# A change to a kernel

A Trainium2 kernel in raw Bass. Each change is traced through the code before it is run; then its result is given, and at the end why.

## The inputs

From the reference program:

~~~python
D_MODEL = 1024
BATCH = 1
SEQ = 256
DEPTH = 1
N_FOX_HEADS = 8
FOX_HEAD_DIM = 64
FOX_WIDTH = N_FOX_HEADS * FOX_HEAD_DIM
N_DIFF_HEADS = 4
DIFF_QK_DIM = 64
DIFF_V_DIM = 2 * DIFF_QK_DIM
DIFF_QK_WIDTH = N_DIFF_HEADS * 2 * DIFF_QK_DIM
DIFF_WIDTH = N_DIFF_HEADS * DIFF_V_DIM
MIX_WIDTH = FOX_WIDTH + DIFF_WIDTH
IN_SIZES = (FOX_WIDTH, FOX_WIDTH, FOX_WIDTH, N_FOX_HEADS,
            DIFF_QK_WIDTH, DIFF_QK_WIDTH, DIFF_WIDTH)
IN_WIDTH = sum(IN_SIZES)
IN_SPLITS = tuple(int(v) for v in np.cumsum(IN_SIZES)[:-1])
ROPE_THETA = 500000.0
ROPE_DIM = DIFF_QK_DIM // 4
D_FF = 2816
FFN_RESIDUAL_WEIGHT = 0.5
Q_BLOCK = 128
RMS_EPS = 1e-6
HG_HEADS = 8
HG_DK = 128
HG_DV = 128
HG_WIDTH = HG_HEADS * HG_DK
HG_CHUNK = 64
AT_HEADS = 8
AT_DH = 128
AT_WIDTH = AT_HEADS * AT_DH
MOBA_BLOCK = 256
MOBA_TOPK = 3
Q_CHUNK = 16
REL_BUCKETS = 32
REL_MAX_DIST = 128
D_FF_2 = -(-8 * D_MODEL // (3 * 256)) * 256
N_BRANCH = 2
NORM_EPS = 1e-6
IN_COLS = sum(IN_SIZES_2)
def setup_inputs(seed=0):
    out = dict(first_inputs(seed))
    for name, value in second_inputs(seed + 1).items():
        if name != "x":
            out[name + "_2"] = value
    return out
def setup_inputs(seed=0):
    import zlib
    import numpy as np
    out = dict(_drawn_inputs(seed))
    spreads = {}
    factors = {'ffn1_post_g': 3.858,
     'mix_post_g': 3.547,
     'fox_forget_b': 8.0,
     'diff_lambda_q1': 8.0,
     'diff_subln_g': 4.626,
     'ffn2_pre_g': 5.476,
     'ffn2_post_g': 7.928,
     'attn_norm_g_2': 5.625,
     'hg_out_norm_g_2': 8.0,
     'q_norm_g_2': 8.0,
     'k_norm_g_2': 8.0,
     'rel_bias_table_2': 5.003,
     'ffn_norm_g_2': 5.363}
    for name, (base, spread) in spreads.items():
        noise = np.random.default_rng([zlib.crc32(name.encode()), seed]).standard_normal(out[name].shape)
        drawn = base * np.exp(spread * noise) if base else spread * noise
        out[name] = __import__('jax').numpy.asarray(drawn.astype(out[name].dtype))
    for name, factor in factors.items():
        out[name] = (out[name] * factor).astype(out[name].dtype)
    return out
~~~

## The kernel

This version passes the check below. Parts that the changes do not touch are left out, as marked.

~~~python
from contextlib import ExitStack
import numpy as np
import concourse.bass as bass
from concourse import mybir
F32 = mybir.dt.float32
F32R = mybir.dt.float32r
BF16 = mybir.dt.bfloat16
U8 = mybir.dt.uint8
ALU = mybir.AluOpType
ACT = mybir.ActivationFunctionType
AX = mybir.AxisListType.X
P = 128
S = 256
TT = S // P
# ... lines 15 to 19 left out
BLK = 512
# ... lines 21 to 31 left out
TOEP = 384
# ... lines 33 to 35 left out
HQ, HF, HI, HG, AQ, AK, AV, G0, G1 = (1024 * n for n in range(9))
# ... lines 37 to 42 left out
N_WIN2 = N_FFN2 + FFN_PIECES
N_WHG = N_WIN2 + 36
N_WAT = N_WHG + 4
N_WOUT2 = N_WAT + 4
N_FFN3 = N_WOUT2 + 4
N_END = N_FFN3 + FFN_PIECES
T_FFN1, T_WIN, T_WOUT, T_FFN2, T_WIN2, T_WHG, T_WAT, T_WOUT2, T_FFN3 = range(9)
TURN_AFTER = {T_WOUT: N_WOUT, T_WAT: N_WHG, T_WOUT2: N_WAT}
# ... lines 51 to 58 stand in the diff
DIFF_FROM, DIFF_LEAD, DIFF_BEHIND = 12, (4, 2), (6, 1, 2)
FOX_LEAD = (3, 3)
FOX_BEHIND = {4: (1, 2), 5: (1, 2), 6: (1, 1), 7: (0, 0)}
# ... lines 62 to 69 stand in the diff
    c = np.zeros((P, C_END), np.float32)
    row, col = np.arange(P)[:, None], np.arange(P)[None, :]
    c[:, C_ID:C_ID + P] = row == col
    c[:, C_TRI:C_TRI + P] = row <= col
    c[:, C_ONES:C_ONES + P] = 1.0
    c[:, C_MASK:C_MASK + P] = np.where(col > row, MASKED, 0.0)
    inv = np.float32(ROPE_THETA) ** (-np.arange(0, 16, 2, dtype=np.float32) / np.float32(16))
    ang = np.arange(S, dtype=np.float32)[:, None] * inv[None, :].astype(np.float32)
# ... lines 78 to 88 stand in the diff
    large = exact + (np.log(nf / exact) / np.log(REL_MAX_DIST / exact) * (REL_BUCKETS - exact)).astype(np.int32)
    bucket = np.where(dist < exact, dist, np.minimum(large, REL_BUCKETS - 1))
    hot = (np.arange(REL_BUCKETS)[:, None] == bucket[None, :]).astype(np.float32)
    return c, lv, hot
def per(ap, m):
    n = ap.shape[1]
    return ap.rearrange("p (k o) -> p k o", o=1).to_broadcast([ap.shape[0], n, m])
def build(nc, x_d, wg_d, wu_d, wd_d, win_d, wout_d, win2_d, whg_d, wat_d, wout2_d,
          fixed_d, rows_d, post_d, rel_d, level_d, hot_d, out_d, row_d, skew_d):
    with ExitStack() as ctx:
        def sb(name, shape, dt=F32):
            return ctx.enter_context(nc.sbuf_tensor(name, shape, dt))
        def sem(name):
            return ctx.enter_context(nc.semaphore(name))
        level = sb("level", [P, N_RADIX, QN], U8)
# ... lines 104 to 116 left out
        with nc.sbuf_tensor("proj_rounded", [P, TT, PROJ], F32R) as proj_rounded:
            pass
        proj = sb("proj", [P, TT, PROJ])
# ... lines 120 to 122 left out
        with nc.sbuf_tensor("hg_attn", [P, 3, 8, P], F32) as attnT:
            pass
        q_sb = sb("att_q", [P, 2, S])
        k_sb = sb("att_k", [P, 2, S])
        e_sb = sb("att_e", [P, 2, 3 * P])
        pT_sb = sb("att_pT", [P, 2, 3 * P])
        dec_sb = sb("att_dec", [P, 2, 3 * P])
# ... lines 130 to 135 stand in the diff
        fgw_split = sb("fgw_split", [P, KT, 2, 8], F32R)
        rows = sb("rows", [P, R_END])
        rel = sb("rel", [REL_BUCKETS, 8])
        mhalf = sb("mhalf", [P, 32])
        lf = sb("lf", [P, 5, TT, 8])
# ... lines 141 to 149 left out
        acc = ctx.enter_context(nc.psum_tensor("acc", [P, TT, 2, BLK], F32))
        gu = ctx.enter_context(nc.psum_tensor("gu", [P, TT, BLK], F32))
        tp = ctx.enter_context(nc.psum_tensor("tp", [P, 2, BLK], F32))
        def block_banks(g):
            b = g - 6
            if b < 6:
                return [gu, acc[:, 0, :, :], acc[:, 1, :, :], acc[:, 0, :, :], tp, acc[:, 0, :, :]][g] if b < 0 else \
                    [gu, acc[:, 0, :, :], acc[:, 1, :, :]][b % 3]
            return [gu, tp][b % 2] if b < 14 else [acc[:, 0, :, :], tp][b % 2]
        FORMER = {3: 1, 5: 3, 9: 6, 10: 7, 11: 8, 12: 9, 14: 12, 15: 13, 16: 14, 17: 15, 18: 16, 19: 17, 21: 19, 22: 20, 23: 21}
        def right_of(ap, m):
            return ap.rearrange("p (b two m) -> p b two m", two=2, m=m)[:, :, 1, :]
        def heads(ap, n):
            return ap.rearrange("p (h n) -> p h n", h=n)
        x_in = [sem(f"x_in{i}") for i in range(2 * TT)]
        part_in = [sem(f"part_in{i}") for i in range(4)]
        tile_turned, tile_hi, tile_lo = sem("tile_turned"), sem("tile_hi"), sem("tile_lo")
        part_hi, part_lo, warm_ready, fixed_in = sem("part_hi"), sem("part_lo"), sem("warm_ready"), sem("fixed_in")
        head_in, bias_parts_in, tail_in = sem("head_in"), sem("bias_parts_in"), sem("tail_in")
        raw_in = [sem(f"raw_in{s}") for s in range(RING)]
        hi_ready, lo_ready, piece_used = sem("hi_ready"), sem("lo_ready"), sem("piece_used")
        row_product, row_copied, row_padded = sem("row_product"), sem("row_copied"), sem("row_padded")
        row_out, rows_spread, bias_in, post_in = sem("row_out"), sem("rows_spread"), sem("bias_in"), sem("post_in")
        dve_setup, act_setup = sem("dve_setup"), sem("act_setup")
        src_ready, turn_full, turn_scaled = sem("src_ready"), sem("turn_full"), sem("turn_scaled")
        act_hi_ready, act_lo_ready = sem("act_hi_ready"), sem("act_lo_ready")
        row_sums, head_squares, head_sums = sem("row_sums"), sem("head_squares"), sem("head_sums")
        rstd_ready, pool_step, dve_step = sem("rstd_ready"), sem("pool_step"), sem("dve_step")
        post_gained = sem("post_gained")
        sil_ready, h_ready, hT_full = sem("sil_ready"), sem("h_ready"), sem("hT_full")
        hT_hi_ready, hT_lo_ready = sem("hT_hi_ready"), sem("hT_lo_ready")
        block_full, gate_sum, up_sum = sem("block_full"), sem("gate_sum"), sem("up_sum")
        gate_scaled, sil_scaled, rstd_turned, rstd_row = (
            sem("gate_scaled"), sem("sil_scaled"), sem("rstd_turned"), sem("rstd_row"))
        acc_bank, gu_first, x_half, post_mean = sem("acc_bank"), sem("gu_first"), sem("x_half"), sem("post_mean")
        evac_a, evac_d = sem("evac_a"), sem("evac_d")
        gate_rows, gate_copied = sem("gate_rows"), sem("gate_copied")
        gate_product, gate_abs, gate_log = sem("gate_product"), sem("gate_abs"), sem("gate_log")
        log_f_ready, decay_sum, aug_ready, aug_out, aug_in = (
            sem("log_f_ready"), sem("decay_sum"), sem("aug_ready"), sem("aug_out"), sem("aug_in"))
        lb_in, lb_exp, lam_in, lam_exp = sem("lb_in"), sem("lb_exp"), sem("lam_in"), sem("lam_exp")
        roped, moba_normed = sem("roped"), sem("moba_normed")
        qkT_full, qT_ready, kT_ready = sem("qkT_full"), sem("qT_ready"), sem("kT_ready")
        scores_done, logits_ready = sem("scores_done"), sem("logits_ready")
        max_found, nmax_ready, exp_done = sem("max_found"), sem("nmax_ready"), sem("exp_done")
# ... lines 195 to 201 stand in the diff
            sem("hg_y"), sem("hg_y0"), sem("hg_built"), sem("hg_spread"), sem("hg_wide"))
        hg_cross, hg_o, hg_gate, hg_out = sem("hg_cross"), sem("hg_o"), sem("hg_gate"), sem("hg_out")
        merge_gates, merged = sem("merge_gates"), sem("merged")
        out_in, last_part = sem("out_in"), sem("last_part")
        EXTRA = {}
# ... lines 207 to 226 left out
        turned = acc[:, 1, :, :]
# ... lines 228 to 239 left out
        def late_both(p):
            return gu[:, :, 0:S] if pair(p)[0] == 1 else heads(late(p), 2)
        def early_both(p):
            return gu[:, :, S:S + P] if pair(p)[0] == 1 else heads(early(p), 2)
# ... lines 244 to 249 left out
        def wout_banks(b):
            return (acc[:, 0, :, :], tp)[b]
        def total(m, t, b):
            return wout_banks(b)[:, t, :] if m == 1 else acc[:, t, b, :]
# ... lines 254 to 284 left out
        def first_gain(i, a):
            at = G_TURN + 4 * FILLS[T_FFN1][i][1] + a
            return cols[:, at:at + 1]
        def scaled_n(f):
            return f - 1
        def turned_place(u, t, h):
            if u in (T_WHG, T_WOUT2):
                return [heads(proj_rounded[:, t, col + h * BLK:col + (h + 1) * BLK], 4) for col in (HF, HG)]
# ... lines 293 to 296 left out
        gate, row = tmp[:, 0, :].rearrange("p (a n) -> p a n", a=2), tmp[:, 1, 0:S]
        turned_rstd, turned_hid = acc[:, 1, 0, 0:S], acc[:, 1, 1, :].rearrange("p (a n) -> p a n", a=2)
        def turn_n(u):
            return 4 * u
        POST = 58
# ... lines 302 to 311 left out
        def norm_n(name, t=0):
            return [(m, a) for m, a, *_ in norms].index((name, t)) + 1
# ... lines 314 to 322 left out
        def head_n(name, t=0):
            return [(m, a) for m, a, *_ in norms if m[:2] != "pr" and m[:2] != "po"].index((name, t)) + 1
# ... lines 325 to 331 left out
        def block_decay(r, t):
            if r == 0:
                return xs[:, t, :]
            at = 512 * t + (None, 0, 384, 480)[r]
            return post[:, at:at + (D >> 2 * r)]
        def to_block_end(r, t):
            if r == 0:
                return tmp[:, t, :]
# ... lines 340 to 350 stand in the diff
                if k >= RING:
                    sp.wait_ge(lo_ready, k - RING + 1 + 3 * r)
                for dst, src in parts:
                    sp.dma_start(dst, src).then_inc(raw_in[k % RING], 16)
            def gate_up(f, k, r, c, j):
# ... lines 356 to 405 left out
            def wide(w, k, r, col, j):
# ... lines 407 to 417 left out
            def post_gain(m):
# ... lines 419 to 422 left out
                sp.dma_start(post[:, :], post_d[m:m + 1, :].to_broadcast([P, D])).then_inc(post_in, 16)
# ... lines 424 to 439 left out
            for t in range(TT):
                for b in range(2):
                    for c in range(2 if t and b else 1):
                        sp.wait_ge(x_half, bank_n(4, t, b) + c)
                        at = slice(b * BLK + c * S, b * BLK + (c + 1) * S) if t and b else slice(b * BLK, (b + 1) * BLK)
                        sp.dma_start(out_d[t * P:(t + 1) * P, at], x[:, t, at]).then_inc(out_in, 16)
            sp.wait_ge(out_in, 16 * (2 * TT + 1))
        @block.tensor
        def _(pe):
# ... lines 449 to 466 left out
            def wide(k, r, banks, j):
                half(k, r, banks, j, 0)
                half(k, r, banks, j, 1)
            def block_half(n0, g0, h, tiles=range(4)):
                g = g0 + h // 4
                if h % 4 == 0 and tiles[0] == 0 and g in FORMER:
                    pe.wait_ge(evac_a, FORMER[g] + 1)
                    pe.wait_ge(evac_d, FORMER[g] + 1)
                half(n0 + h // 2, 0, block_banks(g), h // 2 % 2, h % 2, tiles=tiles)
# ... lines 476 to 571 left out
            def ffn(f, n0, u_next):
# ... lines 573 to 612 left out
                def last_down(k, t):
# ... lines 614 to 616 left out
                    for b in range(2):
                        if t and b and u_next is None:
                            for c in range(2):
                                at = slice(b * BLK + c * S, b * BLK + (c + 1) * S)
# ... lines 621 to 676 left out
            def scores(p):
# ... lines 678 to 690 left out
                if kind == 1:
                    at = [slice(64 * h, 64 * h + 64) for h in range(2)]
# ... lines 693 to 747 left out
            def diff_and_fox():
# ... lines 749 to 754 left out
                def products(n):
                    for _ in range(n):
                        t, a = units.pop(0)
# ... lines 758 to 799 left out
            def q_at(t, h):
                return proj[:, t, HQ + h * P:HQ + (h + 1) * P]
            def k_at(t, h):
                return proj[:, t, HF + h * P:HF + (h + 1) * P]
            def hg_turn(t):
                if t:
                    pe.wait_ge(hg_sig, t)
                    pe.wait_ge(hg_q0, t)
                for n, col in enumerate((HF, HQ)):
                    for h in range(8):
                        mm = pe.transpose(acc[:, n, h // 4, h % 4 * P:(h % 4 + 1) * P],
                                          proj[:, t, col + h * P:col + (h + 1) * P], idn)
                    mm.then_inc(hg_turned, 1)
            def hg_diagonal(t):
# ... lines 814 to 832 stand in the diff
                pe.wait_ge(hg_k, TT * N_RADIX + t + 1)
                pe.wait_ge(hg_copied, HG_BANK_USES + t - 1)
                for h in range(8):
                    mm = pe.matmul(acc[0:64, t, 0, h * 64:(h + 1) * 64], k_at(t, h)[:, 0:64], q_at(t, h)[:, 64:P],
                                   start=True, stop=True)
                mm.then_inc(hg_prod, 1)
            def hg_across():
                pe.wait_ge(hg_q, TT * (N_RADIX + 1) + 1)
                pe.wait_ge(hg_k, TT * (N_RADIX + 1) + 1)
                pe.wait_ge(hg_wide, 1)
                for h in range(8):
                    mm = pe.matmul(acc[:, 0, h // 4, h % 4 * P:(h % 4 + 1) * P], k_at(0, h), q_at(1, h),
# ... lines 845 to 851 stand in the diff
                    v = [proj[:, a, HI + h * P:HI + (h + 1) * P] for a in range(TT)]
                    o = acc[:, t, h // 4, h % 4 * P:(h % 4 + 1) * P]
                    if t:
                        pe.matmul(o, attnT[:, 1, h, :], v[0], start=True, stop=False)
                    mm = pe.matmul(o, attnT[:, 2 if t else 0, h, :], v[t], start=not t, stop=True)
                mm.then_inc(hg_o, 1)
            def attention_between(p0, n0, g0, h0):
                turn_qk(p0)
                block_half(n0, g0, h0)
# ... lines 861 to 873 left out
            pe.matmul(acc[0:8, 0, 0, 0:S], rel[:, :], hot[:, :], start=True, stop=True).then_inc(row_product, 1)
# ... lines 875 to 882 left out
            block_half(N_WIN, 0, 4)
            block_half(N_WIN, 0, 5)
            pe.wait_ge(gate_copied, 1)
            for t in range(TT):
                mm = pe.transpose(tp[:, 0, 16 * t:16 * t + 16], tmp[0:16, 1, t * P:(t + 1) * P], idn[0:16, 0:16])
            mm.then_inc(gate_product, 1)
            for a in range(2, 5):
                block_half(N_WIN, 0, 4 + a)
# ... lines 891 to 895 left out
            for a in range(1, 4):
                block_half(N_WIN, 0, 8 + a)
# ... lines 898 to 916 left out
            for h in range(4, HG_FIRST):
                block_half(N_WIN2, 6, h)
            h = HG_FIRST
            for _ in range(HG_LEAD):
                block_half(N_WIN2, 6, h)
# ... lines 922 to 924 left out
            for t in range(TT):
                hg_turn(t)
                for _ in range(3):
                    block_half(N_WIN2, 6, h)
                    h += 1
            for t in range(TT):
                hg_diagonal(t)
                block_half(N_WIN2, 6, h)
# ... lines 933 to 943 stand in the diff
                hg_wide_level(t)
                block_half(N_WIN2, 6, h)
                h += 1
            hg_across()
            block_half(N_WIN2, 6, h)
            hg_values(0)
            block_half(N_WIN2, 6, h + 1)
            hg_values(1)
            for h in range(h + 2, MOBA_FIRST):
                block_half(N_WIN2, 6, h)
# ... lines 954 to 956 left out
            for t in range(TT):
                pe.wait_ge(src_ready, TT + t + 1)
                fills(T_WHG, from_proj(HQ), 2 * t, 2 * t + 1)
                block_half(N_WIN2, 6, 70 + t)
# ... lines 961 to 963 left out
            for t in range(TT):
                if t:
                    filled(T_WHG, 4)
                for j in range(2):
                    half(N_WHG + j, 0, acc[:, :, 0, :], j, t, T_WHG)
            for j in range(2):
                for t in range(TT):
                    half(N_WHG + 2 + j, 0, acc[:, :, 1, :], j, t, T_WHG)
# ... lines 972 to 990 left out
            for b in range(2):
                for t in range(TT):
                    half(N_WOUT2 + b, 0, acc[:, :, b, :], 0, t, T_WOUT2)
# ... lines 994 to 997 left out
            for b in range(2):
                half(N_WOUT2 + 2 + b, 0, acc[:, :, b, :], 1, 0, T_WOUT2).then_inc(acc_bank, 1)
# ... lines 1000 to 1008 left out
        def _(act):
            def hi(k, r=0):
# ... lines 1011 to 1015 left out
                act.activation(split_weights(k)[0], raw[:, k % RING, :], ACT.Copy).then_inc(hi_ready, 1)
# ... lines 1017 to 1033 left out
            def acc_sums(m, t, b):
                await_bank(act, m, t, b)
                act.wait_ge(row_sums, row_n(f"post{m}", t, b) - 1)
                at = POST + 2 * t + b
                act.activation(junk[:, b * BLK:(b + 1) * BLK], total(m, t, b), ACT.Square,
                               accum_out=sums[:, at:at + 1]).then_inc(row_sums, 1)
# ... lines 1040 to 1059 left out
            def ffn(f, n0, n1):
# ... lines 1061 to 1073 left out
                def hidden(c, a):
                    act.wait_ge(h_ready, h0 + 2 * c + 1 + a)
                    act.activation(hT_hi[:, a, :], hid[:, a, :], ACT.Copy).then_inc(hT_hi_ready, 1)
# ... lines 1077 to 1087 left out
                act.activation(row, turned_rstd, ACT.Copy).then_inc(rstd_row, 1)
                act.wait_ge(hT_full, 3 * f + 1)
                act.activation(hT_hi[:, :, :], turned_hid, ACT.Copy).then_inc(hT_hi_ready, 1)
# ... lines 1091 to 1112 left out
                for t in range(TT):
# ... lines 1114 to 1116 left out
                    act.activation(last_hT(act_hi, t), heads(gu[:, t, 0:S], 2), ACT.Copy).then_inc(hT_hi_ready, 1)
# ... lines 1118 to 1133 left out
            def q_out(p):
                kind, i = pair(p)
                act.wait_ge(qkT_full, p + 1)
                if kind == 1:
                    act.activation(q_sb[:, 0, :], turned[:, 0, 0:S], ACT.Copy, scale=FOX_SCALE).then_inc(qT_ready, 1)
# ... lines 1139 to 1145 left out
            def exps(p):
# ... lines 1147 to 1151 left out
                if pair(p)[0] == 1:
                    n = 4 * (p % 2)
                    for r, part in enumerate((late_half, early_half)):
                        cols = slice(S, 3 * P) if r else slice(0, S)
                        for h in range(2):
                            at = 2 * r + h
                            ins = act.activation(e_sb[:, h, cols], part(p, h), ACT.Exp, bias=nmx[:, n + at:n + at + 1],
                                                 accum_out=den[:, at:at + 1])
# ... lines 1160 to 1169 left out
            def weights_out(p):
# ... lines 1171 to 1174 left out
                act.activation(pT_sb[:, 0, 0:n], turned[:, 0, 0:n], ACT.Copy).then_inc(pT_a, 1)
            def diff_and_fox():
                def first_out(p):
# ... lines 1178 to 1180 left out
                    act.activation(proj[:, 0, MIX + BLK + p * P:MIX + BLK + (p + 1) * P], o_place(p, 0, 0), ACT.Copy,
                                   scale=rden[:, n + 2:n + 3]).then_inc(o_first, 1)
                def squares(i):
                    act.wait_ge(o_out, i + 1)
                    act.wait_ge(o_first, i + 1)
                    for t in range(TT):
                        src = proj[:, t, MIX + BLK + i * P:MIX + BLK + (i + 1) * P]
                        n = 2 * i + t
                        ins = act.activation(junk[:, n * P:(n + 1) * P], src, ACT.Square, accum_out=sums[:, 2 + n:3 + n])
                    ins.then_inc(head_sums, 1)
# ... lines 1191 to 1204 left out
                squares(0)
                exps(2)
                weights_out(2)
                q_out(3)
                first_out(2)
                block_out(N_WIN, 0, 19)
# ... lines 1211 to 1220 stand in the diff
                exps(4)
                next_hi(N_WIN, 0, 21)
                fills(T_WOUT, 0)
                block_out(N_WIN, 0, 23)
                fills(T_WOUT, 1)
# ... lines 1226 to 1256 left out
            def first_hi(j, a, n):
                cut = slice(a * BLK, (a + n) * BLK)
                act.wait_ge(part_in[2 * j + a // 2], 32)
                act.activation(split_weights(j)[0][:, cut], raw[:, j, cut], ACT.Copy)\
                   .then_inc(hi_ready if a + n == 4 else part_hi, 1)
            def first_turned(i, *tiles):
                for a in tiles:
# ... lines 1264 to 1267 left out
                    ins = act.activation(first_place(i, a)[0], first_bank(i, a), ACT.Copy, scale=first_gain(i, a))
# ... lines 1269 to 1272 left out
            def first_setup():
                act.wait_ge(row_product, 1)
                act.activation(proj[0:8, 0, 0:S], acc[0:8, 0, 0, 0:S], ACT.Copy).then_inc(row_copied, 1)
# ... lines 1276 to 1279 left out
                act.activation(fgw_split[:, :, 0, :], fgw[:, :, :], ACT.Copy).then_inc(act_setup, 1)
# ... lines 1281 to 1298 left out
            act.dma_start(skew_d.rearrange("(p h n) -> p h n", p=P, h=8),
                          row_d.rearrange("(o h) n -> o h n", o=1).to_broadcast([P, 8, TOEP])).then_inc(rows_spread, 16)
# ... lines 1301 to 1330 left out
            for t in range(TT):
                z, q = (acc[:, n, :, :].rearrange("p b n -> p (b n)") for n in range(2))
                act.wait_ge(hg_turned, 2 * t + 1)
                act.activation(xs[:, t, :], z, ACT.Sigmoid)
                act.activation(proj[:, t, HF:HF + D], z, ACT.Sigmoid, scale=-1.0).then_inc(hg_sig, 1)
                act.wait_ge(hg_turned, 2 * t + 2)
                act.activation(proj[:, t, HQ:HQ + D], q, ACT.Copy, scale=HG_SCALE).then_inc(hg_q0, 1)
# ... lines 1338 to 1342 left out
            def along(h):
                after(N_WIN2, 6, h)
                if h in MOBA_Q_SQUARES:
                    t = MOBA_Q_SQUARES.index(h)
                    act.wait_ge(hg_k, 2 * TT)
                    act.wait_ge(hg_q, 2 * TT)
                    act.wait_ge(hg_tot, TT)
                    act.wait_ge(evac_a, 16)
                    act.wait_ge(evac_d, 16)
                    act.activation(xs[:, t, :], proj[:, t, AQ:AQ + D], ACT.Square).then_inc(head_squares, 1)
# ... lines 1353 to 1364 stand in the diff
                ins.then_inc(hg_spread, 1)
            for t in range(TT):
                along(h)
                h += 1
                spread(0, t)
            for r in range(N_RADIX):
                for t in range(TT):
                    for hh in range(2):
                        along(h)
                        h += 1
                    if r < N_RADIX - 1:
                        spread(r + 1, t)
                    if r == 0:
                        along(h)
# ... lines 1379 to 1390 stand in the diff
            for t in range(TT):
                act.wait_ge(head_sums, head_n("moba_q", t))
                act.activation(xs[:, t, :], proj[:, t, AK:AK + D], ACT.Square).then_inc(head_squares, 1)
            after(N_WIN2, 6, h)
            for t in range(TT):
                act.wait_ge(hg_o, t + 1)
                act.wait_ge(head_sums, head_n("moba_k", t))
                act.activation(xs[:, t, :], acc[:, t, :, :].rearrange("p b n -> p (b n)"), ACT.Square)\
# ... lines 1399 to 1414 left out
            for t in range(TT):
                act.activation(proj[:, t, G0:G0 + 2 * D], proj[:, t, G0:G0 + 2 * D], ACT.Sigmoid).then_inc(merge_gates, 1)
# ... lines 1417 to 1432 left out
        def _(pool):
# ... lines 1434 to 1458 left out
            def ffn(f):
                h0, s0 = 2 * f * NC, 2 * f * (NC - 2)
                pool.wait_ge(rstd_row, f + 1)
                with pool.Fori(1, NC - 1) as c:
                    for a in range(2):
                        pool.wait_ge(gate_sum, s0 + 2 * c - 1 + a)
                        pool.tensor_tensor(gate[:, a, :], gate[:, a, :], row, ALU.mult).then_inc(gate_scaled, 1)
                        pool.wait_ge(sil_ready, h0 + 2 * c + 1 + a)
                        pool.tensor_tensor(sil[:, a, :], sil[:, a, :], row, ALU.mult).then_inc(sil_scaled, 1)
# ... lines 1468 to 1474 left out
            pool.dma_start(rows[:, :], rows_d.to_broadcast([P, R_END])).then_inc(tail_in, 16)
            pool.dma_start(post[:, 0:N_RADIX * QN], level_d).then_inc(tail_in, 16)
# ... lines 1477 to 1481 left out
            for t in range(TT):
                qk = proj[:, t, DQ:DQ + D].rearrange("p (g n) -> p g n", g=16)
                x1, x2 = qk[:, :, 0:8], qk[:, :, 8:16]
                c, s = (rest[:, C - P + 8 * t:C - P + 8 * t + 8].rearrange("p (o n) -> p o n", o=1).to_broadcast([P, 16, 8])
                        for C in (C_COS, C_SIN))
# ... lines 1487 to 1498 left out
            for a, r in ((fox_q, 0), (fox_k, 1)):
                for h, at in ((0, 64), (1, 0)):
                    pool.dma_start(a[h][at + r:at + r + 1, :, :], bass.AP(tensor=row_d.tensor, offset=h * S, ap=[[8 * S, 1], [2 * S, 4], [1, S]]))                        .then_inc(aug_in, 16)
            norm("diff")
# ... lines 1503 to 1508 stand in the diff
                    f = block_decay(r, t).rearrange("p (b four) -> p b four", four=4)
                    end = to_block_end(r, t).rearrange("p (b two) -> p b two", two=2)
                    whole = block_decay(r + 1, t).rearrange("p (b o) -> p b o", o=1)
                    link(pool.tensor_tensor(end[:, :, 1:2], f[:, :, 2:3], f[:, :, 3:4], ALU.mult))
                    link(pool.tensor_tensor(end[:, :, 0:1], f[:, :, 1:2], end[:, :, 1:2], ALU.mult))
                    ins = pool.tensor_tensor(whole, f[:, :, 0:1], end[:, :, 0:1], ALU.mult)
                    if r < N_RADIX - 1:
# ... lines 1516 to 1519 left out
            for t in range(TT):
                v = heads(proj[:, t, AK:AK + D], 8)
# ... lines 1522 to 1525 left out
            for t in range(TT):
                pool.dma_start(heads(proj[:, t, HI:HI + D], 8),
# ... lines 1528 to 1533 left out
        def _(dve):
# ... lines 1535 to 1550 left out
            def fill_scaled(u, i):
# ... lines 1552 to 1555 left out
                at = G_TURN + 8 * u + 4 * FILLS[u][i][1]
                dve.tensor_tensor(heads(tmp[:, f % 2, :], 4), heads(fill_bank(u, i), 4),
                                  per(cols[:, at:at + 4], P), ALU.mult).then_inc(turn_scaled, 1)
            def fill_rest(u, i):
                f = turn_n(u) + i
                dve.wait_ge(act_hi_ready, f + 1)
                hi, rest = turned_place(u, *FILLS[u][i])
                dve.tensor_tensor(rest, heads(tmp[:, f % 2, :], 4), hi.bitcast(F32), ALU.subtract)\
# ... lines 1564 to 1583 left out
            def mean(m, t):
                at = POST + 2 * t
                dve.wait_ge(row_sums, row_n(f"post{m}", t, 1))
                dve.scalar_tensor_tensor(out=post_ms[:, t:t + 1], in0=sums[:, at:at + 1], scalar=EPS * D,
                                         in1=sums[:, at + 1:at + 2], op0=ALU.add, op1=ALU.add).then_inc(post_mean, 1)
# ... lines 1589 to 1597 left out
            def residual(j, t, b):
                await_bank(dve, j, t, b)
                dve.tensor_tensor(columns(x, t, b), columns(x, t, b), acc[:, t, b, :], ALU.add).then_inc(x_half, 1)
# ... lines 1601 to 1621 left out
            def ffn(f, n0, n1):
# ... lines 1623 to 1631 left out
                def gate_parts(k, r, c, a):
# ... lines 1633 to 1636 left out
                    dve.tensor_reduce(gate[:, a, :], tp[:, a, :].rearrange("p (two n) -> p n two", two=2), AX, ALU.add)                       .then_inc(gate_sum, 1)
                def up_parts(k, r, c, a):
# ... lines 1639 to 1642 left out
                    dve.tensor_reduce(hid[:, a, :], gu[:, a, :].rearrange("p (two n) -> p n two", two=2), AX, ALU.add)                       .then_inc(up_sum, 1)
# ... lines 1644 to 1858 left out
            def attention_between(p0, n0, g0, h0, also=lambda p: None):
                block_out(n0, g0, h0 - 1)
                k_out(p0)
                put_off = [h0 - 1]
                for p in range(p0, p0 + 4):
# ... lines 1864 to 1869 left out
                    put_off = here[0] + here[1]
# ... lines 1871 to 1894 left out
            def first_rest(i, *tiles):
                for a in tiles:
# ... lines 1897 to 1900 left out
                    hi, rest = first_place(i, a)
# ... lines 1902 to 1993 left out
            for t in range(TT):
                dve.wait_ge(hg_sig, t + 1)
                f, k = heads(xs[:, t, :], 8), heads(proj[:, t, HF:HF + D], 8)
                link(dve.tensor_tensor(f, f, per(lb[:, 7, :], P), ALU.mult))
                dve.tensor_tensor(f, f, per(lb[:, 6, :], P), ALU.add).then_inc(hg_f, 1)
                dve.tensor_tensor(k, k, per(lb[:, 7, :], P), ALU.mult).then_inc(hg_k, 1)
                dve.wait_ge(hg_f, t + 1)
                after(N_WIN2, 6, HG_FIRST + 1 + 4 * t)
                if t == 0:
                    after(N_WIN2, 6, HG_FIRST + 3)
# ... lines 2004 to 2018 stand in the diff
                   .then_inc(hg_y, 1)
            def build_first(r, t):
                m = RADIX[r]
                dve.wait_ge(hg_y, TT * r + t + 1)
                dve.wait_ge(hg_y0, TT * r + t + 1)
                dve.tensor_tensor(of_q(r, t, QX, 3)[:, :, :, m:3 * m], of_q(r, t, QY, 2), decays(r, t, 1, 2 * m), ALU.mult)\
                   .then_inc(hg_built, 1)
            def decay_queries(r, t):
                m = RADIX[r]
                dve.wait_ge(hg_spread, TT * r + t + 1)
                dve.wait_ge(hg_built, TT * r + t + 1)
                q = in_blocks(proj[:, t, HQ:HQ + D], m)
                dve.tensor_tensor(q[:, :, :, m:4 * m], of_q(r, t, QX, 3), decays(r, t, 0, 3 * m), ALU.mult).then_inc(hg_q, 1)
# ... lines 2032 to 2038 stand in the diff
                f = block_decay(r, t).rearrange("p (b four) -> p b four", four=4)
                dve.tensor_tensor(k[:, :, 0:2, :], k[:, :, 0:2, :],
                                  end.rearrange("p b (two o) -> p b two o", o=1).to_broadcast([P, D // (4 * m), 2, m]), ALU.mult)
                dve.tensor_tensor(k[:, :, 2, :], k[:, :, 2, :], f[:, :, 3:4].to_broadcast([P, D // (4 * m), m]), ALU.mult)                   .then_inc(hg_k, 1)
            def decay_across():
                last = HG_BANK_USES
                dve.wait_ge(hg_prod, last + 1)
                dve.wait_ge(hg_k, TT * (N_RADIX + 1))
                k = proj[:, 0, HF:HF + D].rearrange("p (h two m) -> p h two m", two=2, m=64)[:, :, 0, :]
                of_tile = [block_decay(N_RADIX, t).rearrange("p (h two) -> p h two", two=2) for t in range(TT)]
                dve.tensor_tensor(k, k, of_tile[0][:, :, 1:2].to_broadcast([P, 8, 64]), ALU.mult).then_inc(hg_k, 1)
                dve.wait_ge(hg_prod, last + 2)
                dve.wait_ge(hg_q, TT * (N_RADIX + 1))
                q = proj[:, 1, HQ:HQ + D].rearrange("p (h two m) -> p h two m", two=2, m=64)[:, :, 1, :]
# ... lines 2053 to 2070 stand in the diff
            def square_sums(name, t):
                dve.wait_ge(head_squares, head_n(name, t) - head_n("diff", 3))
                at = {"moba_q": 26, "moba_k": 42, "hg": 10}[name] + 8 * t
                dve.tensor_reduce(sums[:, at:at + 8], heads(xs[:, t, :], 8), AX, ALU.add).then_inc(head_sums, 1)
            def along(h):
                after(N_WIN2, 6, h)
                if h in MOBA_Q_SQUARES:
                    square_sums("moba_q", MOBA_Q_SQUARES.index(h))
            for t in range(TT):
                dve.wait_ge(hg_prod, t + 1)
                dve.wait_ge(hg_q0, TT)
                q = proj[:, t, HQ:HQ + D]
                dve.tensor_tensor(q, q, xs[:, t, :], ALU.mult).then_inc(hg_q, 1)
                build_second(0, t)
                keep_diagonal(t)
                build_first(0, t)
                along(h)
                h += 1
# ... lines 2089 to 2107 stand in the diff
            decay_across()
            for t in range(TT):
                along(h)
                h += 1
# ... lines 2112 to 2114 left out
            for t in range(TT):
                dve.wait_ge(rstd_ready, norm_n("moba_q", t))
                v = heads(proj[:, t, AQ:AQ + D], 8)
# ... lines 2118 to 2122 left out
            for t in range(TT):
                dve.wait_ge(rstd_ready, norm_n("hg", t))
                dve.tensor_tensor(heads(proj[:, t, HQ:HQ + D], 8), heads(acc[:, t, :, :].rearrange("p b n -> p (b n)"), 8),
# ... lines 2126 to 2145 left out
            def merge_hg(b):
                dve.wait_ge(piece_used, N_WHG + 2 + 2 * b)
                dve.wait_ge(merge_gates, TT)
                for t in range(TT):
                    total, gate = (proj[:, t, col + b * BLK:col + (b + 1) * BLK] for col in (HI, G0))
                    dve.tensor_tensor(total, acc[:, t, b, :], gate, ALU.mult).then_inc(merged, 1)
            def merge_at(b):
                dve.wait_ge(piece_used, N_WAT + 2 + 2 * b)
                s = slice(b * BLK, (b + 1) * BLK)
# ... lines 2155 to 2186 left out
def kernel(**inputs):
# ... lines 2188 to 2191 left out
    const, lv, hot_np = constants()
    one = np.ones((P, 8), np.float32)
# ... lines 2194 to 2196 left out
        return np.repeat(of(name, P, 1), times, axis=1)
# ... lines 2198 to 2228 left out
    row = nc.dram_tensor("bias_rows", (8, TOEP), F32, kind="Internal").ap()
# ... lines 2230 to 2235 left out
~~~

## The check

Each version is built for the chip and then run in the instruction-level simulator with its race detector on. The run must end, and the outputs must be finite and agree with the reference within bounds. A version can fail by a data race, a semaphore race, a deadlock, NaN or inf, wrong values, a read of memory that it has not written, or a refusal by the build. The simulator fills memory that was never written with NaN and refuses most reads of bytes that still belong to an earlier tile.

## Change 1, to the kernel above

~~~diff
--- before.py
+++ after.py
@@ -51,8 +51,8 @@
 BY_TILE, BY_HALF = [(0, 0), (0, 1), (1, 0), (1, 1)], [(0, 0), (1, 0), (0, 1), (1, 1)]
 DIFF_FIRST = [(0, 1), (1, 1), (0, 0), (1, 0)]
 FILLS = [DIFF_FIRST if u == T_WOUT else BY_HALF if u in (T_FFN1, T_WOUT2) else BY_TILE for u in range(9)]
-C_ID, C_TRI, C_ONES, C_MASK, C_COS, C_SIN = 0, 128, 256, 384, 512, 528
-C_END = 544
+C_ID, C_TRI, C_ONES, C_MASK, C_COS, C_SIN, C_SAME = 0, 128, 256, 384, 512, 528, 544
+C_END = 608
 HG_FIRST, HG_LEAD, MOBA_FIRST = 24, 2, 56
 MOBA_Q_SQUARES = [44, 46]
 WIN_GROUPS = [1, 0]
@@ -62,8 +62,9 @@
 BY_B, BY_J = [(0, 0), (0, 1), (1, 0), (1, 1)], [(0, 0), (1, 0), (0, 1), (1, 1)]
 RADIX = [1, 4, 16]
 N_RADIX = len(RADIX)
-QX, QY, QZ, QN = 0, 96, 160, 192
-HG_BANK_USES = TT * (1 + 2 * N_RADIX)
+HALF = 64
+QX, QY, QZ, QN = 0, 48, 80, 96
+HG_BANK_USES = TT * (1 + N_RADIX)
 R_LAM, R_FB, R_END = 0, 256, 264
 G_TURN, G_QG, G_KG, G_GAM, G_END = 0, 72, 73, 74, 90
 def constants():
@@ -78,11 +79,12 @@
     for t in range(TT):
         c[:, C_COS + 8 * t:C_COS + 8 * t + 8] = np.cos(ang[t * P:(t + 1) * P])
         c[:, C_SIN + 8 * t:C_SIN + 8 * t + 8] = np.sin(ang[t * P:(t + 1) * P])
+    c[:, C_SAME:C_SAME + HALF] = row % HALF == np.arange(HALF)[None, :]
     lv = np.zeros((P, N_RADIX, QN), np.float32)
     for r, m in enumerate(RADIX):
         for i, (at, n) in enumerate(((QX, 3 * m), (QY, 2 * m), (QZ, m))):
-            of_block = (np.arange(n * P // (4 * m)) // n)[None, :]
-            lv[:, r, at:at + of_block.size] = (row // (4 * m) == of_block) & (row // m % 4 == i)
+            of_block = (np.arange(n * HALF // (4 * m)) // n)[None, :]
+            lv[:, r, at:at + of_block.size] = (row % HALF // (4 * m) == of_block) & (row // m % 4 == i)
     dist = 255 - np.arange(S)
     exact = REL_BUCKETS // 2
     nf = np.maximum(dist, 1).astype(np.float32)
@@ -130,6 +132,7 @@
         fixed = sb("fixed", [P, G_END + C_END])
         idn, cols, rest = fixed[:, 0:P], fixed[:, P:P + G_END], fixed[:, P + G_END:P + G_END + C_END - P]
         tri, ones, mask = (rest[:, C - P:C] for C in (C_TRI, C_ONES, C_MASK))
+        same = rest[:, C_SAME - P:C_SAME - P + HALF]
         hot = sb("hot", [REL_BUCKETS, S])
         mask16 = sb("mask16", [P, P], BF16)
         fgw = sb("fgw", [P, KT, 8])
@@ -195,7 +198,7 @@
         rden_ready, ratio_ready, mixed = sem("rden_ready"), sem("ratio_ready"), sem("mixed")
         late_exp, late_rden, o_first = sem("late_exp"), sem("late_rden"), sem("o_first")
         pT_full, pT_a, pT_d, pv_done, o_out = sem("pT_full"), sem("pT_a"), sem("pT_d"), sem("pv_done"), sem("o_out")
-        hg_sig, hg_turned, hg_f, hg_q0 = sem("hg_sig"), sem("hg_turned"), sem("hg_f"), sem("hg_q0")
+        hg_zeros, hg_sig, hg_turned, hg_f, hg_q0 = sem("hg_zeros"), sem("hg_sig"), sem("hg_turned"), sem("hg_f"), sem("hg_q0")
         hg_q, hg_k, hg_tot, hg_prod, hg_copied = (
             sem("hg_q"), sem("hg_k"), sem("hg_tot"), sem("hg_prod"), sem("hg_copied"))
         hg_y, hg_y0, hg_built, hg_spread, hg_wide = (
@@ -340,11 +343,13 @@
             at = 512 * t + (None, 256, 448)[r]
             return post[:, at:at + (D >> 2 * r + 1)]
         def hg_queries(t):
-            return proj[:, t, G0:G0 + 8 * QN].rearrange("p (h n) -> p h n", h=8)
-        def product_n(r, t, hh):
-            return TT + 4 * r + 2 * t + hh + 1
+            return proj[:, t, G0:G0 + 16 * QN].rearrange("p (h n) -> p h n", h=16)
+        def packed(t):
+            return attnT[:, 1, 4 * t:4 * t + 4, :].rearrange("p h n -> p (h n)")
+        def product_n(r, t):
+            return TT * (r + 1) + t + 1
         def in_blocks(ap, m):
-            return ap.rearrange("p (h b n) -> p h b n", h=8, n=4 * m)
+            return ap.rearrange("p (h b n) -> p h b n", h=16, n=4 * m)
         @block.sync
         def _(sp):
             def load(k, r, parts):
@@ -814,19 +819,21 @@
                 pe.wait_ge(hg_q0, TT)
                 pe.wait_ge(hg_k, t + 1)
                 for h in range(8):
-                    mm = pe.matmul(acc[:, t, h // 4, h % 4 * P:(h % 4 + 1) * P], k_at(t, h), q_at(t, h),
-                                   start=True, stop=True)
+                    for a in range(2):
+                        at = slice(a * HALF, (a + 1) * HALF)
+                        mm = pe.matmul(acc[at, t, 0, h * HALF:(h + 1) * HALF], k_at(t, h)[:, at], q_at(t, h)[:, at],
+                                       start=True, stop=True)
                 mm.then_inc(hg_prod, 1)
-            def hg_four(r, t, hh):
-                if hh == 0:
-                    pe.wait_ge(hg_built, TT * r + t + 1)
-                    pe.wait_ge(hg_spread, TT * r + t + 1)
-                    pe.wait_ge(hg_k, TT * r + t + 1)
-                pe.wait_ge(hg_copied, product_n(r, t, hh) - 2)
-                for i in range(4):
-                    h = 4 * hh + i
-                    mm = pe.matmul(acc[:, hh, i // 2, i % 2 * 256:i % 2 * 256 + QN], k_at(t, h), hg_queries(t)[:, h, :],
-                                   start=True, stop=True)
+            def hg_four(r, t):
+                pe.wait_ge(hg_built, TT * r + t + 1)
+                pe.wait_ge(hg_spread, TT * r + t + 1)
+                pe.wait_ge(hg_k, TT * r + t + 1)
+                pe.wait_ge(hg_copied, product_n(r, t) - TT)
+                for h in range(8):
+                    for a in range(2):
+                        at = slice(a * HALF, (a + 1) * HALF)
+                        mm = pe.matmul(acc[at, t, h // 4, h % 4 * QN:(h % 4 + 1) * QN], k_at(t, h)[:, at],
+                                       hg_queries(t)[:, 2 * h + a, :], start=True, stop=True)
                 mm.then_inc(hg_prod, 1)
             def hg_wide_level(t):
                 pe.wait_ge(hg_q, TT * N_RADIX + t + 1)
@@ -845,7 +852,7 @@
                                    start=True, stop=True)
                 mm.then_inc(hg_prod, 1)
             def hg_values(t):
-                pe.wait_ge(hg_copied, HG_BANK_USES)
+                pe.wait_ge(hg_zeros, TT)
                 pe.wait_ge(hg_wide, t + 1)
                 pe.wait_ge(hg_cross, 1)
                 for h in range(8):
@@ -933,11 +940,8 @@
                 h += 1
             for r in range(N_RADIX):
                 for t in range(TT):
-                    for hh in range(2):
-                        hg_four(r, t, hh)
-                        block_half(N_WIN2, 6, h)
-                        h += 1
-                    if r == 0:
+                    hg_four(r, t)
+                    for _ in range(3 if r == 0 else 2):
                         block_half(N_WIN2, 6, h)
                         h += 1
             for t in range(TT):
@@ -1211,10 +1215,10 @@
                 next_hi(N_WIN, 0, 17)
                 squares(1)
                 exps(3)
+                squares(2)
                 weights_out(3)
                 q_out(4)
                 first_out(3)
-                squares(2)
                 next_hi(N_WIN, 0, 19)
                 squares(3)
                 q_out(5)
@@ -1353,12 +1357,12 @@
             def spread(r, t):
                 act.wait_ge(hg_q, TT * r + t + 1)
                 if r:
-                    act.wait_ge(hg_prod, product_n(r - 1, t, 1))
+                    act.wait_ge(hg_prod, product_n(r - 1, t))
                 m = RADIX[r]
                 q = in_blocks(proj[:, t, HQ:HQ + D], m)
                 for i, at in ((1, QY), (0, QX), (2, QZ)):
                     n = (3 - i) * m
-                    place = hg_queries(t)[:, :, at:at + n * P // (4 * m)].rearrange("p h (b n) -> p h b n", n=n)
+                    place = hg_queries(t)[:, :, at:at + n * HALF // (4 * m)].rearrange("p h (b n) -> p h b n", n=n)
                     ins = act.activation(place[:, :, :, 0:m], q[:, :, :, (i + 1) * m:(i + 2) * m], ACT.Copy)
                     if i == 1:
                         ins.then_inc(hg_y0, 1)
@@ -1379,12 +1383,17 @@
                         h += 1
             n = HG_BANK_USES + TT
             for t in range(TT):
+                act.wait_ge(hg_copied, product_n(N_RADIX - 1, t))
+                for a in range(2):
+                    at = slice(a * HALF, (a + 1) * HALF)
+                    act.activation(attnT[at, 2 * t, :, at], heads(packed(t)[at, :], 8), ACT.Copy)
                 act.wait_ge(hg_prod, HG_BANK_USES + t + 1)
                 act.activation(attnT[0:64, 2 * t, :, 64:P], heads(acc[0:64, t, 0, :], 8), ACT.Copy).then_inc(hg_wide, 1)
                 along(h)
                 h += 1
             act.wait_ge(evac_a, 18)
             act.wait_ge(evac_d, 18)
+            act.wait_ge(hg_wide, TT)
             act.wait_ge(hg_prod, n + 1)
             act.activation(attnT[:, 1, :, :], heads(acc[:, 0, :, :].rearrange("p b n -> p (b n)"), 8), ACT.Copy)\
                .then_inc(hg_cross, 1)
@@ -1503,6 +1512,10 @@
             norms_between(1)
             ffn(1)
             norms_between(2)
+            pool.wait_ge(hg_turned, 1)
+            for t in range(TT):
+                pool.memset(attnT[HALF:P, 2 * t, :, 0:HALF], 0.0).then_inc(hg_zeros, 1)
+            pool.wait_ge(hg_zeros, TT)
             for t in range(TT):
                 pool.wait_ge(hg_f, t + 1)
                 for r in range(N_RADIX):
@@ -2004,15 +2017,15 @@
             after(N_WIN2, 6, HG_FIRST + 7)
             h = HG_FIRST + 8
             def of_q(r, t, at, n):
-                return hg_queries(t)[:, :, at:at + n * P // 4].rearrange("p h (b n) -> p h b n", n=n * RADIX[r])
+                return hg_queries(t)[:, :, at:at + n * HALF // 4].rearrange("p h (b n) -> p h b n", n=n * RADIX[r])
             def decays(r, t, i, n):
-                f = block_decay(r, t).rearrange("p (h b four) -> p h b four", h=8, four=4)
-                return f[:, :, :, i:i + 1].to_broadcast([P, 8, P // (4 * RADIX[r]), n])
+                f = block_decay(r, t).rearrange("p (h b four) -> p h b four", h=16, four=4)
+                return f[:, :, :, i:i + 1].to_broadcast([P, 16, HALF // (4 * RADIX[r]), n])
             def build_second(r, t):
                 m = RADIX[r]
                 dve.wait_ge(hg_q, TT * r + t + 1)
                 if r:
-                    dve.wait_ge(hg_prod, product_n(r - 1, t, 1))
+                    dve.wait_ge(hg_prod, product_n(r - 1, t))
                     dve.wait_ge(hg_tot, t + 1)
                 q = in_blocks(proj[:, t, HQ:HQ + D], m)
                 dve.tensor_tensor(of_q(r, t, QY, 2)[:, :, :, m:2 * m], q[:, :, :, 3 * m:4 * m], decays(r, t, 2, m), ALU.mult)\
@@ -2032,7 +2045,7 @@
             def decay_keys(r, t):
                 m = RADIX[r]
                 dve.wait_ge(hg_tot, t + 1)
-                dve.wait_ge(hg_prod, product_n(r, t, 1))
+                dve.wait_ge(hg_prod, product_n(r, t))
                 dve.wait_ge(hg_k, TT * r + t + 1)
                 k = proj[:, t, HF:HF + D].rearrange("p (b four m) -> p b four m", four=4, m=m)
                 end = to_block_end(r, t).rearrange("p (b two) -> p b two", two=2)
@@ -2053,18 +2066,19 @@
                 dve.tensor_tensor(q, q, of_tile[1][:, :, 0:1].to_broadcast([P, 8, 64]), ALU.mult).then_inc(hg_q, 1)
             def keep_diagonal(t):
                 dve.wait_ge(hg_prod, t + 1)
-                dve.tensor_tensor(attnT[:, 2 * t, :, :], heads(acc[:, t, :, :].rearrange("p b n -> p (b n)"), 8),
-                                  idn.rearrange("p (o n) -> p o n", o=1).to_broadcast([P, 8, P]), ALU.mult)                   .then_inc(hg_copied, 1)
-            def keep_four(r, t, hh):
+                dve.tensor_tensor(heads(packed(t), 8), heads(acc[:, t, 0, :], 8),
+                                  same.rearrange("p (o n) -> p o n", o=1).to_broadcast([P, 8, HALF]), ALU.mult)\
+                   .then_inc(hg_copied, 1)
+            def keep_four(r, t):
                 m = RADIX[r]
-                dve.wait_ge(hg_prod, product_n(r, t, hh))
-                found = acc[:, hh, :, :].rearrange("p b (two n) -> p (b two) n", two=2)
-                to = attnT[:, 2 * t, 4 * hh:4 * hh + 4, :].rearrange("p h n -> p (h n)").rearrange("p (b n) -> p b n", n=4 * m)
+                dve.wait_ge(hg_prod, product_n(r, t))
+                found = acc[:, t, :, 0:4 * QN].rearrange("p b (four n) -> p b four n", four=4)
+                to = packed(t).rearrange("p (b n) -> p b n", n=4 * m)
                 for i, at in enumerate((QX, QY, QZ)):
-                    wide = (3 - i) * P // 4
+                    wide = (3 - i) * HALF // 4
                     ins = dve.copy_predicated(to[:, :, (i + 1) * m:4 * m],
-                                              level[:, r:r + 1, at:at + wide].to_broadcast([P, 4, wide]),
-                                              found[:, :, at:at + wide])
+                                              level[:, r:r + 1, at:at + wide].to_broadcast([P, 8, wide]),
+                                              found[:, :, :, at:at + wide])
                     if i < 2:
                         link(ins)
                 ins.then_inc(hg_copied, 1)
@@ -2089,19 +2103,18 @@
             put_off = []
             for r in range(N_RADIX):
                 for t in range(TT):
-                    for hh in range(2):
-                        keep_four(r, t, hh)
-                        if put_off:
-                            along(put_off.pop())
-                        if hh:
-                            decay_queries(r, t)
-                            if r < N_RADIX - 1:
-                                build_second(r + 1, t)
-                            decay_keys(r, t)
-                            if r < N_RADIX - 1:
-                                build_first(r + 1, t)
-                        along(h)
-                        h += 1
+                    keep_four(r, t)
+                    if put_off:
+                        along(put_off.pop())
+                    along(h)
+                    decay_queries(r, t)
+                    if r < N_RADIX - 1:
+                        build_second(r + 1, t)
+                    decay_keys(r, t)
+                    if r < N_RADIX - 1:
+                        build_first(r + 1, t)
+                    along(h + 1)
+                    h += 2
                     if r == 0:
                         put_off.append(h)
                         h += 1
~~~

### Trace

1. The diff, hunk by hunk.
   - Constants: C_SAME at 544:608 and C_END 608; QX, QY, QZ, QN become 0, 48, 80, 96; HG_BANK_USES goes from 14 to 8.
   - constants(): the `same` columns, and `lv` taken per half of 64 rows.
   - `same` view of `fixed`; new semaphore `hg_zeros`.
   - `hg_queries` has 16 groups; `packed(t)` is in attnT slot 1; `product_n(r, t)`; `in_blocks` uses h=16.
   - PE: `hg_diagonal` and `hg_four` by halves; `hg_values` waits `hg_zeros`; the `hh` loop goes.
   - ACT: `squares(2)` moves earlier; `spread`; copies from `packed` to slots 0 and 2; a `hg_wide` wait before the cross copy.
   - Pool: two memsets.
   - DVE: `of_q`, `decays`, `keep_diagonal`, `keep_four`, and the loop without `hh`.

2. Space. `fixed` grows by 64*4 = 256 bytes; `level` shrinks from 3*192 to 3*96 bytes, by 288. `rest` is 480 wide and `same` takes 416:480, so it is inside. The staging `post[:, 0:N_RADIX*QN]` is 288 columns. Query space: 16*96 = 1536 = 8*192, unchanged. The load that fills `fixed` is in left-out lines.

3. Do the rearranges divide? `in_blocks` on 1024 columns gives 16 groups of 64/(4m) = 16, 4, 1 blocks. `place` widths are 48, 32, 16 for every m, which fit 0:48, 48:80, 80:96. `decays`: 1024, 256, 64 values give 16*16*4, 16*4*4, 16*1*4. All agree.

4. Is the halved arithmetic right? Group 2h+a is columns h*128+a*64 on, and `k_at(t, h)[:, at]` gives keys of the same half, output on partitions `at`. `lv` uses `row % HALF // (4*m)`, so both partition halves test their own blocks. In `packed`, column h*64+j is query j of the partition's half. For r=2, i=0, `to` is [P,8,48], each column group 16:64, and `found` is heads 2*4 by 48, in the same order. Levels 1, 4, 16 cover a 64-block, the 64-wide level covers keys 0:64 to queries 64:128, and key 64+ to query 0:64 is zero. Correct.

5. PSUM legality. `acc[at, t, 0, ...]` with a=1 starts at partition 64, a column tile position the Trainium skill's TensorE page allows (0/32/64/96), with M=64. Each matmul has start=True and nothing accumulates, so clearing bits in one bank harms no sum. `hg_four` uses h%4*96, at most 384 columns of a bank. `found` has three free dims (2, 4, wide); `tensor_tensor` here already takes [P,16,b,n], also three. Mask [P,8,48] and output [P,128,3] differ in shape while counts are equal, 384, and the former code likewise gave [P,4,96] against [P,128,3]. DVE has one PSUM input.

6. Counts. `hg_prod`: diagonals 1, 2; `product_n` 3..8; wide 9, 10; across 11. `hg_copied`: 1, 2, then 3..8. `hg_four(0,0)` waits 3-2 = 1, the diagonal copy of bank pair 0; `hg_four(1,0)` waits 3; `hg_four(2,1)` waits 6. Each frees `acc[:, t]`. `hg_wide_level` waits 7 and 8: the last reads of acc[:,0] and acc[:,1]. The cross waits n+1 = 11. No read-modify-write in `packed` is unordered: `keep_four(0,0)` waits product 3, before which PE waited copied 1.

7. Are the overwrites guarded? `spread(r)` and `build_second` wait `product_n(r-1, t)`; `decay_keys` waits `product_n(r, t)`; each is incremented after all sixteen matmuls. TensorE matmuls complete in program order, per the skill's TensorE page.

8. Deadlock in the new loops? PE runs halves 34–36, 37–39, 40–41, 42–43, 44–45, 46–47, the same totals. DVE: `keep_four(0,0)`, along 34, 35, put off 36; next 36, 37, 38, put off 39; next 39, 40, 41. Half 40 starts group 16, which needs group 14 (halves 32–35): drained at 35. Half 44 starts group 17, which needs group 15: drained with `along(39)`, after only product 5. `hg_four(2,0)` precedes half 44 and needs built and spread 5, made in round r=1, t=0; ACT's `spread(2,0)` follows halves 40 and 41. `along(44)` on ACT needs evac 16 (groups through half 39), `hg_k` 4, `hg_q` 4: all earlier. No cycle.

9. The memset. attnT (12,288 bytes) lies over att_q, att_k, att_e, att_pT, att_dec. Slots 0 and 2 cover queries, keys, weights, decay. Pool waits `hg_turned` 1, which PE raises after fox attention and the whole second FFN, so PE reads are finished. `hg_turned` needs nothing later on Pool. Pool then waits `hg_zeros` 2 before its `hg_tot` increments, which DVE's `decay_keys` waits on.

10. The expansion. ACT waits `hg_copied` 7 or 8, copies both 64-squares, then copies the wide part with `hg_wide`. ScalarE is FIFO, so that increment covers the two copies, and `act.wait_ge(hg_wide, TT)` orders the reads of `packed` before the cross overwrites slot 1. `hg_values` needs `hg_zeros` 2, `hg_wide` t+1 and `hg_cross`: all four quarters of slots 0 and 2 have a writer. The dropped `hg_copied` wait is kept by `hg_wide_level(1)` earlier on PE.

11. `squares(2)` now precedes `weights_out(3)`. It waits `o_first` 3, raised by `first_out(2)` earlier on ACT, and `o_out` 3, raised by DVE for pair 2. It would stall only if DVE put that output behind something needing ACT's `pT_a` of pair 3. DVE's order there is left out. `head_sums` order stays 0, 1, 2, 3, and the `junk` and `sums` columns are its own.

12. Weighing. No printed line gives a fault. The riskiest new access is the use of slot 1 as `packed` before the cross, closed by `act.wait_ge(hg_wide, TT)`; the zero quarter is closed by `pe.wait_ge(hg_zeros, TT)`. What remains is a possible hang at the moved `squares(2)`, which no printed line establishes. The forecast is a pass.

Verdict before the run: it passes the check (chance of passing: 77 in 100).

### Result

The version passed the check. It also gave the right result on a Trainium2 chip.

## Why change 1 passed

A near version failed with a data race:

~~~text
RaceCondition: Serialization hazard (Pool instruction with Q7 core 0 writing SBUF partitions 64-79 then Pool instruction with Q7 core 4 writing SBUF partitions 64-79): the earlier instruction is Pool instruction #132 and engine Pool is only synchronized with Pool instructions through #130 when the current instruction issues; two Q7 cores both reading, or both writing, the same 16 SBUF partitions at the same time can corrupt data and hang the Pool engine (seen on trn2 hardware). Make the Pool engine wait for the earlier instruction's completion before it issues the current one.
Earlier instruction:
[cut]
~~~

From that version to this one:

~~~diff
--- before.py
+++ after.py
@@ -1394,4 +1394,5 @@
             act.wait_ge(evac_a, 18)
             act.wait_ge(evac_d, 18)
+            act.wait_ge(hg_wide, TT)
             act.wait_ge(hg_prod, n + 1)
             act.activation(attnT[:, 1, :, :], heads(acc[:, 0, :, :].rearrange("p b n -> p (b n)"), 8), ACT.Copy)\
@@ -1515,4 +1516,5 @@
             for t in range(TT):
                 pool.memset(attnT[HALF:P, 2 * t, :, 0:HALF], 0.0).then_inc(hg_zeros, 1)
+            pool.wait_ge(hg_zeros, TT)
             for t in range(TT):
                 pool.wait_ge(hg_f, t + 1)
~~~

The place most easily broken is the new zeroing on Pool. `pool.memset(attnT[HALF:P, 2 * t, :, 0:HALF], 0.0)` starts at partition 64, and the message counts Q7 cores from that start: core 0 writes partitions 64-79 there. A Pool instruction that starts at partition 0 reaches the same partitions with core 4. The tensor_tensor chain that follows, writing `end[:, :, 1:2]` over all partitions, is such an instruction.

The near version lacked `pool.wait_ge(hg_zeros, TT)`. Its message says Pool was synchronized only through #130 while the earlier instruction was #132, so a later write by core 4 met core 0's write on 64-79. The pair is likely the second memset and the first multiply of the chain; the message gives only the first one's number and no buffer. The rule comes from the message: Pool must wait for the earlier instruction's completion. The GPSIMD page agrees that consecutive Pool instructions are no barrier between cores. With the added line, both memsets have completed before the chain issues.

The other added line, `act.wait_ge(hg_wide, TT)`, orders ACT's copies out of `packed` before the cross copy overwrites attnT slot 1. The printed message does not mention that place, and no run shown isolates it: not run.

The trace in hindsight. Step 9 came nearest: it quotes Pool's wait on `hg_zeros` 2, but ties it to `hg_tot` and DVE's `decay_keys`, and never asks which Q7 cores serve a memset starting at partition 64. That risk, the one the near version met, went unexamined. Step 10 is sound on `act.wait_ge(hg_wide, TT)`.

Step 5's comparison with the former code holds: `hh` took four heads, so for m=1 the former output was [P,4*128/4,3] = [P,128,3] and its mask [P,4,96], with equal counts of 384.

Steps 2, 9 and 11 rested partly on left-out lines. The pass settles step 11's doubt about a hang at the moved `squares(2)`.

To carry over. When a Pool memset starting at a partition other than 0 is added before Pool instructions starting at 0, count the Q7 cores from each start and look for a Pool wait on the memset's completion between them.
